# A change to a kernel

A Trainium2 kernel in raw Bass. Each change is traced through the code before it is run; then its result is given, and at the end why.

## The inputs

From the reference program:

~~~python
D_MODEL = 1024
BATCH = 1
SEQ = 128
DEPTH = 2
DEC_BATCH = 1
DEC_SEQ = 128
PAST_LEN = 128
GRID_W = 64
EPS = 1e-6
MIN_GATE = 1e-30
ROPE_BASE = 10000.0
Q_BLOCK = 128
H_DA = 8
DA_QK = 32
DA_V = 64
H_RET = 4
RET_DK = 64
RET_DV = 64
RET_CHUNK = 64
H_HG = 4
HG_DK = 64
HG_DV = 64
HG_CHUNK = 16
D_DA_QK = H_DA * 2 * DA_QK
D_DA_V = H_DA * DA_V
D_RET_QK = H_RET * RET_DK
D_RET_V = H_RET * RET_DV
D_HG_K = H_HG * HG_DK
D_HG_V = H_HG * HG_DV
IN_SPLITS = (D_DA_QK, D_DA_QK, D_DA_V,
             D_RET_QK, D_RET_QK, D_RET_V, D_RET_V,
             D_HG_K, D_HG_K, D_HG_K, D_HG_V, D_HG_V)
D_IN = 2 * D_DA_QK + D_DA_V + 2 * D_RET_QK + 2 * D_RET_V + 3 * D_HG_K + 2 * D_HG_V
D_MIX = D_DA_V + D_RET_V + D_HG_V
N_EXPERTS = 16
N_GROUPS = 4
EXPERTS_PER_GROUP = 4
TOP_K = 2
D_EXPERT = 512
MASKED_SCORE = -2.0
kernel_name = "hybrid_diffusion_prefix_step"
~~~

The reference program's inputs, by name, type and shape:

~~~text
x_prompt: float32 [1, 128, 1024]
x_sample: float32 [1, 128, 1024]
cache_k: float32 [1, 2, 128, 8, 2, 32]
cache_v: float32 [1, 2, 128, 8, 64]
state_ret: float32 [1, 2, 2, 4, 64, 64]
state_hgrn: float32 [1, 2, 2, 4, 64, 64]
c: float32 [1, 1024]
c_ctx: float32 [1024]
w_in: float32 [2, 1024, 3840]
w_out: float32 [2, 1024, 1024]
w_ada: float32 [2, 1024, 6144]
b_ada: float32 [2, 6144]
norm_mix: float32 [2, 1024]
norm_ffn: float32 [2, 1024]
da_qnorm: float32 [2, 32]
da_knorm: float32 [2, 32]
da_lambda: float32 [2, 4, 32]
da_subln: float32 [2, 64]
ret_decay: float32 [2, 2, 4]
ret_norm: float32 [2, 64]
hg_lb: float32 [2, 256]
hg_norm: float32 [2, 64]
w_router: float32 [1024, 16]
router_bias: float32 [16]
w_gate: float32 [2, 16, 1024, 512]
w_up: float32 [2, 16, 1024, 512]
w_down: float32 [2, 16, 512, 1024]
~~~

## The kernel

This version passes the check below. Parts that the changes do not touch are left out, as marked.

~~~python
import itertools
import math
from contextlib import ExitStack
import numpy as np
import concourse.bass as bass
from concourse import mybir
from concourse.alu_op_type import AluOpType as ALU
P = 128
D = 1024
KC = D // P
L = 2
NG = 2
D_IN = 3840
NH, DQ, DV = 8, 32, 64
HR, DR = 4, 64
NE, DE = 16, 512
KE = DE // P
SLOTS = 64
# ... lines 19 to 21 left out
RING = 8
N_SLOTS = 14
HOME = {"eP": 8, "wT": 9, "qc": 10, "ra": 11, "kd": 12, "late": 13}
# ... lines 25 to 29 left out
KH = KC // 2
BLK = 512
# ... lines 32 to 43 left out
def host_constants():
# ... lines 45 to 68 left out
    c["slot"] = np.tile(np.arange(SLOTS)[None], (P, 1))
# ... lines 70 to 75 left out
class Ledger:
# ... lines 77 to 88 left out
    def value(self, sem, where, n, cum, turn):
# ... lines 90 to 96 left out
        if t("T0"):
            rounds = turn if where[0] == "T" else cum[l + (where[0] == "A")]
# ... lines 99 to 102 left out
class Counts:
# ... lines 104 to 106 left out
        self.last = None
# ... lines 108 to 116 left out
    def before(self, sem, l=None):
        return self.value(sem, f"L{self.l if l is None else l}", 0)
    def of(self, *label, l=None):
        return self.sem(self.find(label, l)[0])
    def at(self, *label, l=None):
        return self.value(*self.find(label, l))
    def makes(self, *label):
        self.last = (label[0], *self.led.made(label[0], label))
        return self.sem(label[0])
    def last_value(self):
        return self.value(*self.last)
    def claim(self, b):
        where, n = self.led.made(f"bank{b}_claim")
        t = self.led.totals
        for w in SECTIONS:
            t[(f"bank{b}_free", w)] = t.get((f"bank{b}_full", w), 0)
        return self.value(f"bank{b}_free", where, n - 1)
    def fills(self, b, *label):
        self.led.made(f"bank{b}_full", label)
        return self.sem(f"bank{b}_full")
    def freed(self, read, *label):
        sem, where, n = self.find(read)
        sem = sem.replace("_full", "_free")
        if label:
            self.led.found[((where, self.led.turn) if where[0] == "T" else where, *label)] = (sem, where, n)
        self.last = (sem, where, n)
        return self.sem(sem)
    def bank(self, *read):
        return int(self.find(read)[0][4])
# ... lines 146 to 151 left out
def build(nc, io, known, final=False):
# ... lines 153 to 159 left out
    with ExitStack() as ctx:
        sems = {}
        def S(name):
            if name not in sems:
                sems[name] = ctx.enter_context(nc.semaphore(name))
            return sems[name]
        def sb(name, *shape):
            return ctx.enter_context(nc.sbuf_tensor(name, [P, *shape], f32))
        ps = ctx.enter_context(nc.psum_tensor("ps", [P, 8, BLK], f32))
# ... lines 169 to 172 left out
        hnT = sb("hnT", KC, NG * P)
        modX, modG = sb("modX", BLK), sb("modG", BLK)
        modTs = sb("modT", L, 4, KC, NG)
        C = {}
# ... lines 177 to 182 left out
        condT, silT, sile = sb("condT", NG, KC), sb("silT", KC, 32), sb("sile", NG, KC)
# ... lines 184 to 188 left out
        nrmTs = part(mods, 0, L * 2 * KC).rearrange("p (l a k) -> p l a k", l=L, a=2)
        badaTs = part(mods, L * 2 * KC, L * 4 * KC).rearrange("p (l a k) -> p l a k", l=L, a=4)
# ... lines 191 to 200 left out
        wrt, rbias = C["wrt"].rearrange("p (k e) -> p k e", k=KC), C["rbias"]
# ... lines 202 to 208 left out
        sq, late = sb("sq", D), sb("late", 4 * BLK + 64)
        t1, nsq = part(late, 0, D), part(late, D, BLK)
        rt = part(late, 3 * BLK, 14 * NG * NE).rearrange("p (i g e) -> p i g e", i=14, g=NG)
        stat = part(late, 4 * BLK - 64, NG * 64).rearrange("p (g n) -> p g n", g=NG)
        xy = sb("xy", 2, HR, NG * P)
        X, Y = xy[:, 0], xy[:, 1]
        fa = sb("fa", 2 * HR * NG * P)
        F = fa[:, 0:HR * NG * P].rearrange("p (h t) -> p h t", h=HR)
        A = fa[:, HR * NG * P:2 * HR * NG * P].rearrange("p (g h t) -> p g h t", g=NG, h=HR)
# ... lines 218 to 227 left out
        gt, seatno = sb("gt", NG, NE), sb("seatno", NG, NE)
        need = sb("need", 8)
# ... lines 230 to 240 left out
        seat, seatG, picked_token, seatT1 = (by_group(pf[:, 4 * D + i * NG * P:4 * D + (i + 1) * NG * P]) for i in range(4))
# ... lines 242 to 249 left out
        zeros = zero[:].bitcast(mybir.dt.bfloat16)
        def flat_slot(s):
            if s < RING:
                return ring[:, s].rearrange("p k n -> p (k n)")
            return (eP[:, 1], wT[:].rearrange("p a n -> p (a n)"), home_qc[:], home_ra[:], home_kd[:], late[:, 0:4 * BLK])[s - RING]
        kept = {"e0": eP[:, 0], "e1": eP[:, 1], "wT": flat_slot(HOME["wT"]), "kc": home_kc[:], "es": home_es[:],
                "hn": hnT[:].rearrange("p k t -> p (k t)"), "xy": xy[:].rearrange("p a h t -> p (a h t)"), "fa": fa[:]}
        def by_k(s, n):
            return flat_slot(s)[:, 0:KH * n].rearrange("p (k n) -> p k n", n=n)
        def tok(g):
            return slice(g * P, (g + 1) * P)
# ... lines 261 to 268 left out
        def passes(g):
            return (0,) if g == 0 else (0, 1)
        def eslot(g, p):
            return 0 if g == 0 else 1 - p
        gates_out = ap["gates"]
# ... lines 274 to 280 stand in the diff
        block = ctx.enter_context(nc.Block())
        def one(i):
            return slice(i, i + 1)
        def count_of_rounds(e, i):
            e.sem_inc(S("rounds_seen"), 1)
            return e.value_load(roundsi[0:1, one(i)], min_val=0, max_val=4 * L)
        @block.sync
        def _(sp):
# ... lines 289 to 291 left out
            for s in range(N_SLOTS):
                sp.sem_inc(c.makes(f"slot{s}_used"), 1)
            def load(dst_cols, src, s=None):
                if s is None:
                    s = n_loads[0] % RING
                    n_loads[0] += 1
                where, n = led.made(f"slot{s}_load")
                t = led.totals
                for w in SECTIONS:
                    t[(f"slot{s}_used", w)] = t.get((f"slot{s}_load", w), 0)
                sp.wait_ge(S(f"slot{s}_used"), c.value(f"slot{s}_used", where, n - 1))
                sp.dma_start(dst_cols(s), src).then_inc(S(f"slot{s}_loaded"), 16)
            def load_ada(l, what, k):
                wide = lambda s: ring[:, s:s + 1].rearrange("p o k n -> p o (k n)").rearrange("p o (v n) -> p o v n", v=2)
                a, b = ADA[what]
                load(wide, w_ada[:, one(l), k, a:b + 1:b - a])
            for l in range(L):
# ... lines 309 to 312 left out
                def first_loads(*labels, slots):
                    for label in labels:
                        sp.wait_ge(c.of(*label), c.at(*label))
                        sp.sem_inc(S("homes_seen"), 1)
                    led.where = f"T{l}"
                    for s in slots:
                        if s in FIRST_OF_TURN:
                            load(flat_slot, experts[FIRST_OF_TURN.index(s), 0], s)
                            led.made(f"slot{s}_load", n=TURNS // 2 - 1)
                        else:
                            load(flat_slot, experts[0, TURN_ORDER[l].index(s)], s)
                            led.made(f"slot{s}_load", n=TURNS - 1)
                    led.where = f"L{l}"
                def keep(home, *labels):
                    for label in labels:
# ... lines 328 to 336 stand in the diff
                        sp.wait_ge(S(f"{home}_spent"), c.cum[l])
# ... lines 338 to 343 stand in the diff
                    if l and name == "f":
                        for step in IN_CHANGE:
                            load_ada(*step)
                    for step in itertools.islice(steps, behind):
                        load_ada(*step)
                keep("fa", ("hkd",))
                for step in steps:
# ... lines 351 to 356 left out
                first_loads(slots=TURN_ORDER[l][1:5])
                keep("e0", ("wPT", 1, 1, 1))
                keep("wT", ("dao", 1, 1))
                first_loads(("ro", 1), slots=(HOME["ra"], HOME["kd"]))
                first_loads(slots=TURN_ORDER[l][7:9])
                keep("xy", ("x1", 1))
                first_loads(slots=TURN_ORDER[l][9:])
                keep("kc", ("hstate",))
                keep("hn", ("rows", 1, 1))
                sp.wait_ge(S("rounds"), l + 2)
                first_loads(slots=(HOME["late"],))
                keep("es", ("mixed", 0), ("mixed", 1), ("stored",), ("stored_state",))
                led.where = f"T{l}"
                until = sp.alloc_register(f"pairs_until{l}")
                def turn_load(s, at, nth, uses):
                    sp.wait_ge(S(f"slot{s}_used"), led.value(f"slot{s}_used", f"T{l}", 0, c.cum, 0) + uses)
                    sp.dma_start(flat_slot(s), experts[nth, at].rearrange("i p m -> p (i m)")).then_inc(S(f"slot{s}_loaded"), 16)
                pairs = TURNS // 2
                with sp.Fori(pairs * c.cum[l] if l else 0, until) as q:
                    odd = sp.snap(q % pairs * 2 + 1)
                    even = sp.snap((q + 1) % pairs * 2)
# ... lines 378 to 383 left out
                    sp.wait_ge(S("blocks"), l + 2)
# ... lines 385 to 391 left out
        def _(pe):
            c = Counts(led, S)
            led.where = "start"
            n_slots, n_tr, owed = [0], [0], []
            def mm(*a, **k):
                ins = nc.tensor.matmul(*a, **k)
                return ins
            def pay(ins):
                if owed:
                    s = owed.pop(0)
                    ins.then_inc(S(f"{s}_spent" if s in KEPT else f"slot{s}_used"), 1)
                return ins
            def slot(s=None):
                if s is None:
                    s = n_slots[0] % RING
                    n_slots[0] += 1
                pe.wait_ge(S(f"slot{s}_loaded"), c.loads(s))
                return s
            def sweep(out, lhs, rhs, n, free_group=False):
                for k in range(n):
                    last = mm(out, lhs(k), rhs(k), start=(k == 0), stop=(k == n - 1), skip_group_check=free_group)
                    if k < n - 1:
                        pay(last)
                return last
            def step_pattern(i, d):
                return C["tri"][:, (2 * i + d) * P:(2 * i + d + 1) * P]
            def bank_of_transposes(label, sources, b=None):
# ... lines 419 to 421 left out
                pe.wait_ge(S(f"bank{b}_free"), c.claim(b))
                for i, src in enumerate(sources):
                    last = nc.tensor.transpose(ps[:, b, i * P:(i + 1) * P], src, C["ident"][:])
# ... lines 425 to 432 left out
            def stream_zeros(b, n):
                for _ in range(n):
                    mm(ps[:, b, :], zeros[:, 0:P], zeros[:, 0:BLK], start=True, stop=True, skip_group_check=True)
            def claim_for_norm():
                b = (0, 3)[n_tr[0] % 2]
                n_tr[0] += 1
                pe.wait_ge(S(f"bank{b}_free"), c.claim(b))
                return b
            def normalized_group(stage, factors, g, ahead=None, first=None):
                xv = xs[:, g].rearrange("p (k q) -> p k q", k=KC)
                for h in range(2):
# ... lines 444 to 448 left out
                        last = nc.tensor.transpose(ps[:, b, k * P:(k + 1) * P], xv[:, KH * h + k, :], C["ident"][:])
                        if k < KH - 1:
                            pay(last)
                    last.then_inc(c.fills(b, stage + "T", g, h), 1)
            def copied_group(stage, g):
                for h in range(2):
                    pe.wait_ge(c.of(stage + "S", g, h), c.at(stage + "S", g, h))
            for b in range(8):
                pe.sem_inc(c.makes(f"bank{b}_free"), 1)
            pe.wait_ge(c.of("silT"), c.at("silT"))
            ada_done = [0, 0]
            def ada_step(l, what, k):
                b = 1
                if k == 0:
                    pe.wait_ge(S(f"bank{b}_free"), c.claim(b))
                s = slot()
                cols = ring[:, s].rearrange("p k n -> p (k n)")
                for j in range(4):
                    last = mm(ps[32 * j:32 * j + 32, b, :], silT[:, k, :], cols[:, j * BLK:(j + 1) * BLK], start=(k == 0), stop=(k == KC - 1))
                    if not (k == KC - 1 and j == 3):
                        pay(last)
                owed.append(s)
                if k == KC - 1:
                    last.then_inc(c.fills(b, "ada", l, what), 1)
# ... lines 473 to 477 left out
            for l in range(L):
# ... lines 479 to 481 left out
                def modulation_by_feature(l, norm, b=0):
                    pe.wait_ge(c.of("modX", l, norm), c.at("modX", l, norm))
                    pe.wait_ge(S(f"bank{b}_free"), c.claim(b))
                    for k in range(KH):
                        last = nc.tensor.transpose(ps[:, b, k * P:(k + 1) * P], modX[:, k * P:(k + 1) * P], C["ident"][:])
                        if k < KH - 1:
                            pay(last)
                    last.then_inc(c.fills(b, "modT", l, norm), 1)
# ... lines 490 to 506 stand in the diff
                    label = ("hn1S", g, half) if l else (f"hn1S{g}", half)
                    pe.wait_ge(c.of(*label), c.at(*label))
                turn_of_banks = itertools.cycle((2, 3, 0))
                def next_bank():
                    b = next(turn_of_banks)
                    pe.wait_ge(S(f"bank{b}_free"), c.claim(b))
                    return b
                def by_head(name, p, ss):
                    b = next_bank()
                    for hl in range(2):
                        h = 2 * p + hl
                        for k in range(KC):
                            for d in range(2):
                                col = 64 * h + 256 * d
                                last = mm(ps[64 * d:64 * d + 64, b, 256 * hl:256 * (hl + 1)], by_k(ss[k // KH], 512)[:, k % KH, col:col + 64], hnT[:, k, :], start=(k == 0), stop=(k == KC - 1), skip_group_check=True)
                                if not (hl and k == KC - 1 and d):
                                    pay(last)
                    last.then_inc(c.fills(b, "projP", name, p), 1)
                    if p:
                        owed.extend(ss)
                def by_head_and_group(name, p, ss, b):
                    for g in range(NG):
                        if l and g:
                            normalized_group("hn1", "xn1", 1)
                        for hl in range(2):
                            h = 2 * p + hl
                            for k in range(KC):
                                if not hl and not k % KH:
                                    wait_for_input(g, k // KH)
                                for d in range(2):
                                    col = 64 * h + 256 * d
                                    last = mm(ps[64 * d:64 * d + 64, b, 256 * hl + P * g:256 * hl + P * (g + 1)], by_k(ss[k // KH], 512)[:, k % KH, col:col + 64], hnT[:, k, tok(g)], start=(k == 0), stop=(k == KC - 1), skip_group_check=True)
                                    if not (g and hl and k == KC - 1 and d):
                                        pay(last)
                    last.then_inc(c.fills(b, "projP", name, p), 1)
                def queries_by_head_pair(ss):
# ... lines 543 to 548 left out
                    last.then_inc(c.fills(b, "projP", "q"), 1)
                    owed.extend(ss)
                def by_head_pair(a, hp, ss, b=None):
                    b = next_bank() if b is None else b
                    for k in range(KC):
                        col = 256 * a + P * hp
# ... lines 555 to 622 left out
                def da_scores(g, p):
# ... lines 624 to 630 left out
                    for mi in range(nm):
                        m = p * nm + mi
                        for j in range(4):
# ... lines 634 to 636 left out
                            if mi == nm - 1:
                                last.then_inc(c.fills(4 + j, "score", g, p, j), 1)
# ... lines 639 to 644 left out
                def da_values(g, p):
# ... lines 646 to 656 left out
                    last.then_inc(c.fills(b, "dao", g, p), 1)
                def ret_scores(g):
                    for hl in range(2):
                        pe.wait_ge(S(f"bank{4 + 2 * g + hl}_free"), c.claim(4 + 2 * g + hl))
                    pe.wait_ge(c.of("projS", "r", 0), c.at("projS", "r", 0))
                    pe.wait_ge(c.of("projS", "r", 1), c.at("projS", "r", 1))
                    for hp in range(2):
                        for hl in range(2):
                            q = slice(64 * hl, 64 * hl + 64)
                            last = mm(ps[:, 4 + 2 * g + hl, hp * P:(hp + 1) * P], rkT[q, hp, tok(g)], rqT[q, hp, tok(g)], start=True, stop=True)
                            if hp:
                                last.then_inc(c.fills(4 + 2 * g + hl, "rS", g, hl), 1)
                def ret_values(g):
# ... lines 670 to 674 left out
                    for h in range(HR):
                        to = ps[:, b, h * DR:(h + 1) * DR]
                        last = mm(to, rA[:, g, h, :], proj[:, g, T_RV + h * DR:T_RV + (h + 1) * DR], start=True, stop=not g)
                        if g:
                            for d in range(2):
                                last = mm(to, rqi[:, d, h // 2, :], s0r[:, d, h, :], start=False, stop=(d == 1))
                    last.then_inc(c.fills(b, "ro", g), 1)
                blocks = {}
                def open_block(name):
                    blocks[name] = [slot(RING), slot(RING + 1)] if name == "f" else [slot(), slot()]
# ... lines 685 to 696 stand in the diff
                ada_behind("q")
                ss = open_block("a")
                b = by_token("a", 0, 0, ss)
                by_token("a", 0, 1, ss, b)
                b = by_token("a", 1, 0, ss)
# ... lines 702 to 770 left out
                def out_of(n, g):
                    ss = out_slots[n // 2]
                    b = 4 + 2 * (n % 2) + g
                    pe.wait_ge(S(f"bank{b}_free"), c.claim(b))
                    last = sweep(ps[:, b, 0:256], lambda k: hnT[:, k, tok(g)], lambda k: by_k(ss[k // KH], BLK)[:, k % KH, 256 * (n % 2):256 * (n % 2 + 1)], KC)
                    last.then_inc(c.fills(b, "out", n, g), 1)
# ... lines 777 to 787 left out
                copied_group("mix", 1)
                out_of(0, 1)
                out_of(1, 1)
                normalized_group("hn2", "xn2", 0)
                end_state(1, "h", T_GI)
# ... lines 793 to 800 stand in the diff
                for b in range(4, 8):
                    pe.wait_ge(S(f"bank{b}_free"), c.claim(b))
                    mm(ps[:, b, :], zeros[:, 0:P], zeros[:, 0:BLK], start=True, stop=False, skip_group_check=True)
                scores(1).then_inc(c.fills(2, "router"), 1)
                def row_bank(g, h):
                    bank_of_transposes(("rows", g, h), [hnT[:, 4 * h + k, g * P:(g + 1) * P] for k in range(4)])
# ... lines 807 to 811 left out
                pe.wait_ge(S("bank2_free"), c.claim(2))
# ... lines 813 to 819 left out
                last.then_inc(c.fills(2, "ahead"), 1)
# ... lines 821 to 823 left out
                pe.wait_ge(S("bank0_free"), c.claim(0))
                stream_zeros(0, 5)
                mm(ps[:, 0, :], zeros[:, 0:P], zeros[:, 0:BLK], start=True, stop=True).then_inc(c.fills(0, "idle"), 1)
                mm(ps[:, 0, :], zeros[:, 0:P], zeros[:, 0:BLK], start=True, stop=True).then_inc(S("bank0_free"), 1)
                pe.wait_ge(S("rounds"), l + 2)
                c.cum[l + 1] = count_of_rounds(pe, l + 1)
                with pe.Fori(c.cum[l], c.cum[l + 1]) as r:
# ... lines 831 to 833 left out
                    def gather():
                        led.turn = 0
                        pe.wait_ge(c.of("seat", 0), c.at("seat", 0))
                        for half in range(2):
                            pe.wait_ge(S(f"bank{half}_free"), c.claim(half))
# ... lines 839 to 843 left out
                            last.then_inc(c.fills(half, "xT", half), 1)
# ... lines 845 to 934 left out
        def _(dve):
            c = Counts(led, S)
            led.where = "start"
            tt, ts, stt = v.tensor_tensor, v.tensor_scalar, v.scalar_tensor_tensor
            step = ["dve_step"]
            def st(ins, *label):
                ins.then_inc(c.makes(*(label or (step[0],))), 1)
                dve.wait_ge(S(c.last[0]), c.last_value())
            def red(out, in_, op=ALU.add):
                return v.tensor_reduce(out=out, in_=in_, axis=AX, op=op)
            def cols(a, g, n, h=HR):
# ... lines 946 to 948 left out
            st(v.tensor_copy(roundsi[:], roundsf[:]), "rounds")
# ... lines 950 to 960 left out
            for l in range(L):
                c.l = l
                led.where = f"L{l}"
                modT = modTs[:, l]
                def normed(stage, g):
                    dve.wait_ge(c.of(stage + "r", g), c.at(stage + "r", g))
                    for h in range(2):
                        half = slice(h * BLK, (h + 1) * BLK)
                        st(ts(xs[:, g, half], x[:, g, half], stat[:, g, 2:3], None, ALU.mult), stage, g, h)
                def modulation_by_feature(l, norm):
                    dve.wait_ge(c.of("modT", l, norm), c.at("modT", l, norm))
                    b = c.bank("modT", l, norm)
                    strips = ps[:, b].rearrange("p (k j r) -> p j k r", k=KH, j=4)
                    for a in range(2):
                        at = 2 * norm + a
                        ins = tt(modTs[:, l, at].rearrange("p (h k) g -> p h k g", h=2), strips[:, 2 * a:2 * a + 2, :, 0:NG],
                                 badaTs[:, l, at].rearrange("p (h k o) -> p h k o", h=2, o=1).broadcast_to([P, 2, KH, NG]), ALU.add)
                    ins.then_inc(c.freed(("modT", l, norm)), 1)
                    dve.wait_ge(S(c.last[0]), c.last_value())
                    st(stt(out=modTs[:, l, 2 * norm + 1], in0=modTs[:, l, 2 * norm + 1], scalar=1.0, in1=nrmTs[:, l, norm].rearrange("p (k o) -> p k o", o=1).broadcast_to([P, KC, NG]), op0=ALU.add, op1=ALU.mult), "modS", l, norm)
# ... lines 981 to 983 left out
                def shifted(stage, a, halves):
                    dve.wait_ge(c.of("modS", l, a, l=l - (a == 0)), c.at("modS", l, a, l=l - (a == 0)))
                    for g, h in halves:
                        dve.wait_ge(c.of(stage + "T", g, h), c.at(stage + "T", g, h))
                        b = c.bank(stage + "T", g, h)
                        for k in range(4):
                            kc = 4 * h + k
                            ins = ts(hnT[:, kc, tok(g)], ps[:, b, k * P:(k + 1) * P], modT[:, 2 * a + 1, kc, one(g)], modT[:, 2 * a, kc, one(g)], ALU.mult, ALU.add)
                        ins.then_inc(c.freed((stage + "T", g, h), stage + "S", g, h), 1)
                        dve.wait_ge(S(c.last[0]), c.last_value())
                if l == 0:
                    for h in range(2):
                        dve.wait_ge(c.of("hn1T", 0, h), c.at("hn1T", 0, h))
                        b = c.bank("hn1T", 0, h)
                        v.tensor_copy(hnT[:, KH * h:KH * (h + 1), 0:P], ps[:, b].rearrange("p (k t) -> p k t", k=KH)).then_inc(c.freed(("hn1T", 0, h)), 1)
                        dve.wait_ge(S(c.last[0]), c.last_value())
                    dve.wait_ge(c.of("mod_dma"), c.at("mod_dma"))
                    bound = t1[:, 0:HR]
# ... lines 1002 to 1012 stand in the diff
                    for l_ in range(L):
                        st(tt(lbin[:, l_], lbin[:, l_], t1[:, HR:2 * HR], ALU.mult))
                    st(tt(bound, lbin[:, 0], lbin[:, 1], ALU.add))
                    st(tt(lbt[:, 0], lbin[:, 0], lbin[:, 0], ALU.subtract))
                    st(tt(lbt[:, 1], bound, lbin[:, 0], ALU.subtract))
                    st(ts(oml[:].rearrange("p l h -> p (l h)"), lbt[:].rearrange("p l h -> p (l h)"), -1.0, 1.0, ALU.mult, ALU.add))
# ... lines 1019 to 1049 left out
                def gates(p):
                    E, R = e2[:, p], F[:, 2 * p:2 * p + 2, :].rearrange("p h t -> p (h t)")
                    dve.wait_ge(c.of("projP", "f", p), c.at("projP", "f", p))
                    b = c.bank("projP", "f", p)
                    ts(E, ps[:, b], -80.0, None, ALU.max).then_inc(c.freed(("projP", "f", p), "zc", p), 1)
                    dve.wait_ge(S(c.last[0]), c.last_value())
# ... lines 1056 to 1067 left out
                def queries():
                    E = e2[:, 0]
# ... lines 1070 to 1073 left out
                    for to, at in ((Y, 0), (X, 64)):
                        for hl in range(2):
                            q = slice(64 * hl, 64 * hl + 64)
                            ins = tt(to[at:at + 64].rearrange("p (hp hl) t -> p hl hp t", hl=2)[:, hl], dhd(ps[q, b]), dhd(E[q]), ALU.mult)
# ... lines 1078 to 1095 left out
                    v.tensor_copy(proj[:, g, T_OF[name]:T_OF[name] + BLK], ps[:, b]).then_inc(c.freed(("projP", name, g), "projS", name, g), 1)
# ... lines 1097 to 1128 left out
                def merged(g):
                    dve.wait_ge(c.of("hY", g, NLV), c.at("hY", g, NLV))
                    first, second = (Y, X) if g else (X, Y)
# ... lines 1132 to 1140 left out
                def normed_maps(g):
                    both = both_of(g)
# ... lines 1143 to 1147 left out
                def rotated_maps(g):
                    both = both_of(g)
# ... lines 1150 to 1158 left out
                def group_norm(read, n, w, g, at, base):
# ... lines 1160 to 1168 left out
                    ins = tt(out, out, w[:].rearrange("p (o d) -> p o d", o=1).broadcast_to([P, n, 64]), ALU.mult)
                    return ins, out
                def da_norm(g, p, *label):
                    n = 8 // (1 + g)
                    ins, _ = group_norm(("dao", g, p), n, subln, g, 16 + 4 * p, 256 * p)
                    st(ins, *label)
                def gated_norm(name, w, g, at, base, col, *label):
                    ins, out = group_norm((name, g), HR, w, g, at, base)
# ... lines 1177 to 1191 left out
                def differences(g, p):
# ... lines 1193 to 1199 left out
                    for hd in range(n // 2):
                        i0 = 2 * hd
                        first, second = (eP[:, s, i * nk * P:(i + 1) * nk * P] for i in (i0, i0 + 1))
# ... lines 1203 to 1279 left out
                def first_residual(n, g):
# ... lines 1281 to 1283 left out
                    tt(t1[:, 0:256], ps[:, 4 + 2 * (n % 2) + g, 0:256], gbuf1[:, g, sl], ALU.mult).then_inc(c.freed(("out", n, g)), 1)
                    dve.wait_ge(S(c.last[0]), c.last_value())
# ... lines 1286 to 1323 left out
                first_best(rt[:, 9], "rank16", NE, rt[:, 10], rt[:, 11])
                st(stt(out=rt[:, 9], in0=rt[:, 10], scalar=-1e30, in1=rt[:, 9], op0=ALU.mult, op1=ALU.add))
                first_best(rt[:, 9], "rank16", NE, rt[:, 12], rt[:, 11])
                st(tt(rt[:, 13], rt[:, 10], rt[:, 12], ALU.add), "picks", 0)
                st(tt(rt[:, 10], rt[:, 13], sc, ALU.mult))
                st(red(stat[:, 0, 0:NG], rt[:, 10]))
                st(v.reciprocal(stat[:, 0, 2:4], stat[:, 0, 0:NG]))
# ... lines 1331 to 1343 stand in the diff
                        first = seatno[:, g, 0:2].rearrange("p (e o) -> p e o", o=1).broadcast_to([P, 2, SLOTS])
                        st(tt(seat[:, g].rearrange("p (e s) -> p e s", e=2), C["slot"][:].rearrange("p (o s) -> p o s", o=1).broadcast_to([P, 2, SLOTS]), first, ALU.is_equal), "seat", g - 1)
                def gated_seats(t, to, *label):
                    for g in range(NG):
                        for e in range(2):
# ... lines 1349 to 1357 left out
                with dve.Fori(c.cum[l], c.cum[l + 1]) as r:
# ... lines 1359 to 1371 left out
                    both = ps[:, c.bank("seatT")]
# ... lines 1373 to 1376 left out
                    v.tensor_copy(seatT[1], by_group(both[:, NG * P:2 * NG * P])).then_inc(c.freed(("seatT",), "seatTs"), 1)
                    dve.wait_ge(S(c.last[0]), c.last_value())
                    for t in range(TURNS):
# ... lines 1380 to 1383 left out
                        if t == TURNS - 1:
                            ts(seatno[:], seatno[:], -float(SLOTS), None, ALU.add).then_inc(S("later_seats"), 1)
# ... lines 1386 to 1390 left out
                        tt(gs, ps[:, 2], ge, ALU.mult).then_inc(c.freed(("gu", 0)), 1)
                        dve.wait_ge(S(c.last[0]), c.last_value())
                        dve.wait_ge(c.of("gu", 1), c.at("gu", 1))
                        tt(act, ps[:, 3], gs, ALU.mult).then_inc(c.freed(("gu", 1), "act"), 1)
                        dve.wait_ge(S(c.last[0]), c.last_value())
# ... lines 1396 to 1416 left out
        def _(acte):
            c = Counts(led, S)
            led.where = "start"
            def st(ins, *label):
                ins.then_inc(c.makes(*(label or (step[0],))), 1)
                acte.wait_ge(S(c.last[0]), c.last_value())
            act_ = nc.scalar.activation
            step = ["act_step"]
# ... lines 1425 to 1430 left out
            def evac(read, out, *label, fn=None):
                acte.wait_ge(c.of(*read), c.at(*read))
                b = c.bank(*read)
                src = ps[:, b]
                (nc.scalar.copy(out, src) if fn is None else fn(src)).then_inc(c.freed(read, *label), 1)
                acte.wait_ge(S(c.last[0]), c.last_value())
            nc.scalar.preload_act_table_set("natural_log_exp_and_others")
            for name in ("stored", "mixed", "x2"):
                acte.sem_inc(c.makes(name), 1)
# ... lines 1440 to 1444 left out
            for l in range(L):
                c.l = l
                led.where = f"L{l}"
                modT = modTs[:, l]
# ... lines 1449 to 1471 left out
                def modulation(l, what, norm):
                    if l and not norm:
                        acte.wait_ge(c.of("modT", 0, 1), c.at("modT", 0, 1))
                    evac(("ada", l, what), modX[:], "modX", l, norm)
                def shifted(stage, a):
                    acte.wait_ge(c.of("modS", l, a, l=l - (a == 0)), c.at("modS", l, a, l=l - (a == 0)))
                    for h in (1,):
                        acte.wait_ge(c.of(stage + "T", 1, h), c.at(stage + "T", 1, h))
                        b = c.bank(stage + "T", 1, h)
                        for k in range(4):
                            kc = 4 * h + k
                            ins = act_(hnT[:, kc, P:2 * P], ps[:, b, k * P:(k + 1) * P], AF.Identity, bias=modT[:, 2 * a, kc, 1:2], scale=modT[:, 2 * a + 1, kc, 1:2])
                        ins.then_inc(c.freed((stage + "T", 1, h), stage + "S", 1, h), 1)
                        acte.wait_ge(S(c.last[0]), c.last_value())
# ... lines 1486 to 1497 stand in the diff
                    led.found[(led.where, "lbe")] = led.found[(led.where, "lbe", L - 1)]
                else:
                    shifted("hn1", 0)
                def gate_rows(l):
                    if l:
                        acte.wait_ge(c.of("gates_out", l=0), c.at("gates_out", l=0))
                    evac(("ada", l, "g"), modG[:], "gate_rows", l)
# ... lines 1505 to 1546 left out
                def exponentials(g, p):
# ... lines 1548 to 1550 left out
                    for j in range(4):
                        for mi in range(nm):
                            i = mi * 4 + j
                            ins = ex_(eP[:, s, i * nk * P:(i + 1) * nk * P], ps[:, 4 + j, mi * nk * P:(mi + 1) * nk * P], DQ ** -0.5, bias=neg[:, i:i + 1], accum_out=sums[:, i:i + 1])
# ... lines 1555 to 1656 left out
        def _(pool):
# ... lines 1658 to 1710 left out
            for l in range(L):
# ... lines 1712 to 1723 left out
                if not l:
                    pool.wait_ge(c.of("projP", "f", 0), c.at("projP", "f", 0))
                    pool.dma_start(C["later"][:], ap["later"]).then_inc(S("later_dma"), 16)
# ... lines 1727 to 1734 left out
                pool.sem_inc(c.makes("hT", 0), 1)
# ... lines 1736 to 1751 left out
                for a in range(2):
                    for h in range(2):
                        row = 32 * (2 * a + h)
                        pool.dma_start(modG[row:row + NG, :], ap["b_ada"][one(l), (2 + 3 * a) * D + h * BLK:(2 + 3 * a) * D + (h + 1) * BLK].broadcast_to([NG, BLK]), accum_op=ALU.add).then_inc(S("bias"), 16)
                led.made("bias", ("bias",), 64)
                pool.wait_ge(c.of("bias"), c.at("bias"))
# ... lines 1758 to 1763 left out
                for g in range(NG):
                    pool.wait_ge(c.of("hM", g), c.at("hM", g))
                    pool.sem_inc(S("homes_free"), 1)
                gate_rows(l, 0, gbuf1, "gate1")
# ... lines 1768 to 1774 stand in the diff
    bada = np.asarray(inputs["b_ada"]).reshape(L, 6, KC, P)
    lb = np.asarray(inputs["hg_lb"]).reshape(L, HR, DR).transpose(2, 0, 1)
    packs = {"begin": ("ident",)}
    packs["later"] = tuple(n for n in consts if n not in packs["begin"])
    out = {"cond": np.concatenate([by_part(inputs["c_ctx"]), by_part(inputs["c"])], 1)}
    out["mods"] = np.concatenate([np.stack([feature(inputs["norm_mix"]), feature(inputs["norm_ffn"])], 2).reshape(P, -1),
                                  bada[:, (0, 1, 3, 4)].transpose(3, 0, 1, 2).reshape(P, -1),
# ... lines 1782 to 1788 left out
    ret = np.asarray(inputs["state_ret"])[0].reshape(L, 2, HR // 2, 2, DR, DR)
    out["s0r"] = ret.transpose(0, 3, 4, 1, 2, 5).reshape(L, P, 2, HR // 2, DR)
    return {n: np.ascontiguousarray(a, dtype=np.float32) for n, a in out.items()}, packs
def laid_out(inputs):
    halves = lambda a, k: a.reshape(*a.shape[:-2], 2, k, P, a.shape[-1]).swapaxes(-3, -2)
    w_in = np.asarray(inputs["w_in"])
# ... lines 1795 to 1800 stand in the diff
_OUTS = [("o_yp", (1, P, D)), ("o_ys", (1, P, D)), ("o_k", (1, L, P, NH, 2, DQ)), ("o_v", (1, L, P, NH, DV)),
         ("o_ret", (1, L, 2, HR, DR, DR)), ("o_hg", (1, L, 2, HR, DR, DR))]
def kernel(**inputs):
    import concourse.bacc as bacc
    from concourse.bass_utils import run_bass_kernel_spmd
    weights = laid_out(inputs)
# ... lines 1807 to 1827 left out
~~~

## The check

Each version is built for the chip and then run in the instruction-level simulator with its race detector on. The run must end, and the outputs must be finite and agree with the reference within bounds. A version can fail by a data race, a semaphore race, a deadlock, NaN or inf, wrong values, a read of memory that it has not written, or a refusal by the build. The simulator fills memory that was never written with NaN and refuses most reads of bytes that still belong to an earlier tile. The race detector takes semaphore waits and drains, with what follows from them, as order. Queue order serves between TensorE's matmuls and transposes, except in the row-tile case below; on another engine it does not order a compute instruction's write after an earlier compute instruction's read, whatever the distance. It also counts as data races, when nothing orders them, two engines on one PSUM bank and 32-partition quadrant, reads included; two matmuls from different row tiles of one tiling mode into one bank and quadrant; and two Pool instructions in which different Q7 cores both read or both write the same 16 partitions, the cores being counted from each operand's start partition. A wait on an engine's compute instruction covers its earlier compute instructions. Most reads of SBUF or PSUM bytes last written under another tensor's name are refused, padding included.

## Change 1, to the kernel above

~~~diff
--- before.py
+++ after.py
@@ -274,7 +274,6 @@
         rows_out = [ap[f"token_rows{l}"] for l in range(L)]
         w_ada = ap["w_ada"].rearrange("l (p k) (v n) -> p l k v n", k=KC, n=D)
         ADA = {"x": (0, 1), "g": (2, 5), "y": (3, 4)}
-        EARLY = [(0, "x", k) for k in range(KC)]
         IN_CHANGE = [(1, "g", k) for k in range(AT_CHANGE)]
         LATER = [[(0, "g", k) for k in range(KC)] + [(0, "y", k) for k in range(KC)] + [(1, "x", k) for k in range(KC)],
                  [(1, "g", k) for k in range(AT_CHANGE, KC)] + [(1, "y", k) for k in range(KC)]]
@@ -328,9 +327,8 @@
                         sp.wait_ge(c.of(*label), c.at(*label))
                         sp.sem_inc(S("homes_seen"), 1)
                     sp.dma_start(kept[home], experts[KEPT.index(home), TURN_LOADS - 1]).then_inc(S(f"{home}_kept"), 16)
-                if l == 0:
-                    for step in EARLY:
-                        load_ada(*step)
+                def load_early(half, i):
+                    load(flat_slot, ap["w_early"][KC // 2 * half + i])
                 steps = iter(LATER[l])
                 if l:
                     for home in ("wT", "e1"):
@@ -338,6 +336,9 @@
                         sp.sem_inc(S("homes_seen"), 1)
                 for (name, col, n), behind in zip(IN_BLOCKS, ADA_BEHIND[l]):
                     for r in range(2):
+                        if not l and name == "f":
+                            for i in range(KC // 2):
+                                load_early(r, i)
                         size = P * KH * n
                         at = D * IN_AT[name] + r * size
                         load(lambda s: flat_slot(s)[:, 0:KH * n], ap["w_in"][l, at:at + size].rearrange("(p m) -> p m", p=P), RING + r if name == "f" else None)
@@ -490,17 +491,37 @@
                 def at_change(b):
                     for step in IN_CHANGE:
                         ada_step(*step)
+                def early_step(half, i):
+                    b = (1, 5)[half]
+                    if not i:
+                        pe.wait_ge(S(f"bank{b}_free"), c.claim(b))
+                    s = slot()
+                    cols = flat_slot(s)
+                    for j in range(4):
+                        last = mm(ps[32 * j:32 * j + 32, b, :], silT[:, 2 * i + j // 2, :], cols[:, j * BLK:(j + 1) * BLK], start=(i == 0), stop=(i == KC // 2 - 1))
+                        if not (i == KC // 2 - 1 and j == 3):
+                            pay(last)
+                    owed.append(s)
+                    if i == KC // 2 - 1:
+                        last.then_inc(c.fills(b, "early", half), 1)
+                def early_modulation(half):
+                    b = (1, 5)[half]
+                    pe.wait_ge(c.of("modX", 0, 0, half), c.at("modX", 0, 0, half))
+                    pe.wait_ge(S(f"bank{b}_free"), c.claim(b))
+                    for k in range(KH):
+                        last = nc.tensor.transpose(ps[:, b, k * P:(k + 1) * P], modX[:, k * P:(k + 1) * P], C["ident"][:])
+                        if k < KH - 1:
+                            pay(last)
+                    last.then_inc(c.fills(b, "modT", 0, 0, half), 1)
                 if l == 0:
                     b = claim_for_norm()
-                    for step in EARLY[0:5]:
-                        ada_step(*step)
+                    for i in range(KC // 2):
+                        early_step(0, i)
                         stream_zeros(b, 3)
                     pe.wait_ge(c.of("begin_dma"), c.at("begin_dma"))
                     normalized_group("hn1", "xn1", 0, first=b)
                     normalized_group("hn1", "xn1", 1)
-                    for step in EARLY[5:]:
-                        ada_step(*step)
-                    modulation_by_feature(0, 0)
+                    early_modulation(0)
                 else:
                     normalized_group("hn1", "xn1", 0, at_change)
                 def wait_for_input(g, half):
@@ -685,12 +706,39 @@
                     return blocks[name]
                 def ada_behind(name):
                     ada_steps(ADA_BEHIND[l]["fqabirvs".index(name)])
+                def first_block(half, s, banks):
+                    for p in range(2):
+                        for hl in range(2):
+                            h = 2 * p + hl
+                            for g in range(NG):
+                                if not p and not hl:
+                                    wait_for_input(g, half)
+                                for k in range(KH):
+                                    for d in range(2):
+                                        col = 64 * h + 256 * d
+                                        last = mm(ps[64 * d:64 * d + 64, banks[p], 256 * hl + P * g:256 * hl + P * (g + 1)], by_k(s, 512)[:, k, col:col + 64], hnT[:, KH * half + k, tok(g)], start=False, stop=(half == 1 and k == KH - 1), skip_group_check=True)
+                                        if not (half and hl and g and k == KH - 1 and d):
+                                            pay(last)
+                            if not half and h < 2:
+                                early_step(1, 2 * h)
+                                early_step(1, 2 * h + 1)
+                            elif not half and h == 2:
+                                early_modulation(1)
+                        if half:
+                            last.then_inc(c.fills(banks[p], "projP", "f", p), 1)
+                    owed.append(s)
                 b = next_bank()
                 if not l:
-                    stream_zeros(b, 5)
-                ss = open_block("f")
-                by_head_and_group("f", 0, ss, b)
-                by_head("f", 1, ss)
+                    banks = (b, next_bank())
+                    stream_zeros(b, 2)
+                    for b in banks:
+                        mm(ps[:, b, :], zeros[:, 0:P], zeros[:, 0:BLK], start=True, stop=False, skip_group_check=True)
+                    first_block(0, slot(RING), banks)
+                    first_block(1, slot(RING + 1), banks)
+                else:
+                    ss = open_block("f")
+                    by_head_and_group("f", 0, ss, b)
+                    by_head("f", 1, ss)
                 ada_behind("f")
                 ss = open_block("q")
                 queries_by_head_pair(ss)
@@ -793,8 +841,13 @@
                 out_of(2, 1)
                 out_of(3, 1)
                 def scores(g):
-                    copied_group("hn2", g)
-                    return sweep(ps[:, 2, g * NE:(g + 1) * NE], lambda k: hnT[:, k, tok(g)], lambda k: wrt[:, k, :], KC)
+                    for k in range(KC):
+                        if k % KH == 0:
+                            pe.wait_ge(c.of("hn2S", g, k // KH), c.at("hn2S", g, k // KH))
+                        last = mm(ps[:, 2, g * NE:(g + 1) * NE], hnT[:, k, tok(g)], wrt[:, k, :], start=(k == 0), stop=(k == KC - 1))
+                        if k < KC - 1:
+                            pay(last)
+                    return last
                 pe.wait_ge(S("bank2_free"), c.claim(2))
                 scores(0)
                 normalized_group("hn2", "xn2", 1, lambda b: stream_zeros(b, 9))
@@ -1002,11 +1055,18 @@
                     st(tt(bound, lbin[:, 0], lbin[:, 1], ALU.max))
                     for l_ in range(L):
                         st(tt(lbt[:, l_], lbin[:, l_], bound, ALU.subtract), "lbd", l_)
-                    modulation_by_feature(0, 0)
-                    for k in range(KC):
-                        ins = ts(hnT[:, k, 0:P], hnT[:, k, 0:P], modT[:, 1, k, 0:1], modT[:, 0, k, 0:1], ALU.mult, ALU.add)
-                        if k % KH == KH - 1:
-                            ins.then_inc(c.makes("hn1S0", k // KH), 1)
+                    for half in range(2):
+                        dve.wait_ge(c.of("modT", 0, 0, half), c.at("modT", 0, 0, half))
+                        strips = ps[:, c.bank("modT", 0, 0, half)].rearrange("p (k j r) -> p j k r", k=KH, j=4)
+                        hk = slice(KH * half, KH * (half + 1))
+                        both = modTs[:, 0, 0:2, hk]
+                        st(tt(both, strips[:, 0:2, :, 0:NG], badaTs[:, 0, 0:2, hk].rearrange("p a (k o) -> p a k o", o=1).broadcast_to([P, 2, KH, NG]), ALU.add))
+                        tt(both, both, strips[:, 2:4, :, 0:NG], ALU.add).then_inc(c.freed(("modT", 0, 0, half)), 1)
+                        dve.wait_ge(S(c.last[0]), c.last_value())
+                        st(stt(out=modTs[:, 0, 1, hk], in0=modTs[:, 0, 1, hk], scalar=1.0, in1=nrmTs[:, 0, 0, hk].rearrange("p (k o) -> p k o", o=1).broadcast_to([P, KH, NG]), op0=ALU.add, op1=ALU.mult), "modS", 0, 0, half)
+                        for k in range(KH * half, KH * (half + 1)):
+                            ins = ts(hnT[:, k, 0:P], hnT[:, k, 0:P], modT[:, 1, k, 0:1], modT[:, 0, k, 0:1], ALU.mult, ALU.add)
+                        ins.then_inc(c.makes("hn1S0", half), 1)
                     dve.wait_ge(c.of("lbe"), c.at("lbe"))
                     st(tt(bound, lbin[:, 0], lbin[:, 1], ALU.add))
                     st(v.reciprocal(t1[:, HR:2 * HR], bound))
@@ -1331,13 +1391,13 @@
                 st(tt(gt[:], rt[:, 10], stat[:, 0, 2:4].rearrange("p (g o) -> p g o", o=1).broadcast_to([P, NG, NE]), ALU.mult))
                 st(ts(rt[:, 9], rt[:, 13], -FAR, FAR, ALU.mult, ALU.add))
                 dve.wait_ge(c.of("ahead"), c.at("ahead"))
-                st(tt(seatno[:], rt[:, 9], ps[:, 2, 0:NG * NE].rearrange("p (g e) -> p g e", g=NG), ALU.add))
-                red(need[:, 0:1], ps[:, 2, 2 * NE:3 * NE], ALU.max).then_inc(c.freed(("ahead",)), 1)
-                dve.wait_ge(S(c.last[0]), c.last_value())
+                st(red(need[:, 0:1], ps[:, 2, 2 * NE:3 * NE], ALU.max))
                 n_over = NG * P // SLOTS
                 st(tt(need[:, 1:1 + n_over], C["over"][:], need[:, 0:1].broadcast_to([P, n_over]), ALU.is_lt))
                 st(red(need[:, 6:7], need[:, 1:1 + n_over]))
                 st(tt(roundsi[:, one(l + 1)], need[:, 6:7], roundsf[:, one(l)], ALU.add), "rounds")
+                tt(seatno[:], rt[:, 9], ps[:, 2, 0:NG * NE].rearrange("p (g e) -> p g e", g=NG), ALU.add).then_inc(c.freed(("ahead",)), 1)
+                dve.wait_ge(S(c.last[0]), c.last_value())
                 modulation_later = l + 1 < L
                 def seats():
                     for g in range(NG):
@@ -1486,12 +1546,14 @@
                 if l == 0:
                     for h in range(2):
                         evac(("hn1T", 1, h), None, fn=lambda src: nc.scalar.copy(hnT[:, KH * h:KH * (h + 1), P:2 * P], src.rearrange("p (k t) -> p k t", k=KH)))
-                    modulation(0, "x", 0)
-                    acte.wait_ge(c.of("modS", 0, 0), c.at("modS", 0, 0))
-                    for k in range(KC):
-                        ins = act_(hnT[:, k, P:2 * P], hnT[:, k, P:2 * P], AF.Identity, bias=modT[:, 0, k, 1:2], scale=modT[:, 1, k, 1:2])
-                        if k % KH == KH - 1:
-                            ins.then_inc(c.makes("hn1S1", k // KH), 1)
+                    for half in range(2):
+                        if half:
+                            acte.wait_ge(c.of("modT", 0, 0, 0), c.at("modT", 0, 0, 0))
+                        evac(("early", half), modX[:], "modX", 0, 0, half)
+                        acte.wait_ge(c.of("modS", 0, 0, half), c.at("modS", 0, 0, half))
+                        for k in range(KH * half, KH * (half + 1)):
+                            ins = act_(hnT[:, k, P:2 * P], hnT[:, k, P:2 * P], AF.Identity, bias=modT[:, 0, k, 1:2], scale=modT[:, 1, k, 1:2])
+                        ins.then_inc(c.makes("hn1S1", half), 1)
                     acte.wait_ge(c.of("lbd", L - 1), c.at("lbd", L - 1))
                     for l_ in range(L):
                         st(ex_(lbin[:, l_], lbt[:, l_]), "lbe", l_)
@@ -1768,7 +1830,7 @@
             rows_of_turns(L - 1)
             second_residual(L - 1)
     return dict(led.count), dict(led.found)
-_INS = ["x_prompt", "x_sample", "w_in", "w_out", "w_ada", "b_ada", "w_experts"]
+_INS = ["x_prompt", "x_sample", "w_in", "w_out", "w_ada", "w_early", "b_ada", "w_experts"]
 def packed(inputs, consts):
     by_part = lambda a: np.asarray(a).reshape(P, -1)
     feature = lambda a: np.asarray(a).reshape(L, KC, P).transpose(2, 0, 1)
@@ -1795,6 +1857,8 @@
     out = {"w_in": np.concatenate([halves(w_in[:, :, col:col + n], KH).reshape(L, -1) for _, col, n in IN_BLOCKS], 1)}
     w_out = np.asarray(inputs["w_out"]).reshape(L, D, 2, BLK).transpose(0, 2, 1, 3)
     out["w_out"] = halves(w_out, KH).reshape(L, 2, 2, P, KH * BLK)
+    first = np.asarray(inputs["w_ada"])[0].reshape(P, KC // 2, 2, 6, 2, BLK)[:, :, :, 0:2]
+    out["w_early"] = first.transpose(4, 1, 0, 2, 3, 5).reshape(KC, P, 4 * BLK)
     by_turn = lambda n, k: halves(np.asarray(inputs[n]), k).reshape(L, TURNS, 2, 2, P, 4 * BLK).swapaxes(2, 3)
     out["w_experts"] = np.stack([by_turn("w_gate", KH), by_turn("w_up", KH), by_turn("w_down", KE // 2)], 2).reshape(L, TURNS * TURN_LOADS, P, 4 * BLK)
     return {n: np.ascontiguousarray(a, dtype=np.float32) for n, a in out.items()}
~~~

### Trace

1. The hunks in order.
- SP: `EARLY` goes. `load_early(half, i)` loads `w_early` rows through ring slots, four before each half of block "f" at l=0.
- PE: `early_step` and `early_modulation` use banks 1 and 5, with labels "early", "modX 0 0 half" and "modT 0 0 half".
- PE: `first_block` keeps both "f" banks open over the two halves at l=0.
- PE: `scores` waits for "hn2S" half by half.
- DVE: the l=0 modulation is done per half into `modTs` and `hnT`.
- DVE: in the router, the `seatno` add moves behind "rounds"; bank 2 is now freed by that add.
- ACT: modX and the group-1 hnT scaling are done per half.
- Host: `w_early` joins `_INS` and `laid_out`.

2. Layout of `w_early`. `reshape(P, 4, 2, 6, 2, BLK)[:, :, :, 0:2]` then `transpose(4,1,0,2,3,5)` gives (half, i, p, q, v, 512), reshaped to (8, 128, 2048). `flat_slot(s)` of a ring slot holds 2048 columns, so shapes agree. Column strip j is 2q+v, and `silT[:, 2 * i + j // 2, :]` takes k = 2i+q. Strips 0 and 1 therefore carry shift and scale for even k, and strips 2 and 3 for odd k. DVE adds `strips[:, 0:2]` and then `strips[:, 2:4]`, which is the full sum. How `build` binds `_INS` to arrays is left out.

3. Do SP and PE agree on slots? SP at l=0: early rows 0 to 3 in slots 0 to 3, w_in half 0 in slot 8, early rows 4 to 7 in slots 4 to 7, w_in half 1 in slot 9. PE: `early_step(0, 0..3)` takes slots 0 to 3, `slot(RING)` is 8, `early_step(1, 0..3)` inside `first_block(0, ...)` takes 4 to 7, then `slot(RING + 1)` is 9. The orders match. Each slot is appended to `owed` after its last matmul and paid by a later one. The instructions that carry a fill (i=3, j=3, and the last of each p in half 1) skip `pay`.

4. Could PE, ACT and DVE wait in a circle? PE fills bank 1, then makes the four hn1T fills, then waits modX half 0. ACT evacuates hn1T 1 0 and 1 1, then "early" 0. DVE takes hn1T 0 0 and 0 1, then modT half 0, then makes modS half 0 and hn1S0 half 0. ACT makes hn1S1 half 0. PE then runs h=0 with early rows 4 and 5, h=1 with 6 and 7, and at h=2 waits modX half 1. ACT reaches it after `wait_ge(c.of("modT", 0, 0, 0), ...)`, already passed. DVE's half 1 then lets `first_block(1, ...)` go. No cycle appears, and the modT wait also protects modX from overwriting before its transposes.

5. PSUM in `first_block`. `turn_of_banks` gives 2 and 3. One start=True zero matmul of 128 partitions by 512 columns per bank clears and sets the bits and writes zeros. The Trainium skill's PSUM page says a matmul without `first_mm` adds where the bit is set, so the start=False matmuls accumulate from zero over both halves. Early work uses bank 5, so it does not clear these bits. Its four quadrants j each start at i=0; zero regions are per bank and quadrant, so they are independent.

6. DVE operands: each `tt` has one PSUM and one SBUF input, which is legal. `both` is [128, 2, 4, 2], as are the strips slices and the broadcast bias. DVE's half 1 writes kc 4 to 7 while ACT reads kc 0 to 3 of `modT`: disjoint bytes. PE's reads of hnT half 0 are likewise disjoint from the writes to half 1. Chained operations wait through `st` or `wait_ge(S(c.last[0]), ...)`.

7. `scores` waits at k=0 and k=4 for the two halves before the matmuls that read them. Both are passed by the end, so `row_bank` after `scores(1)` stays covered. Closed.

8. The router move. New DVE order: `red(need[:, 0:1], ...)`, two small operations, `st(tt(roundsi...), "rounds")`, then `tt(seatno[:], rt[:, 9], ps[:, 2, 0:NG * NE]..., ALU.add)`. Does anyone take "rounds" as leave to reuse something that `seatno` still reads? Bank 2 is safe: its free count now comes from the moved add, and PE's next use must claim it. The other operand is `rt[:, 9]`.

9. Where is `rt`? `rt = part(late, 3 * BLK, 14 * NG * NE)` starts at column 1536 of `late` and has 448 columns. Index 9 covers 1536+288 to 1536+320, that is 1824 to 1856. `flat_slot(13)` is `late[:, 0:4 * BLK]`, columns 0 to 2048, which includes those bytes.

10. Who writes slot 13? SP: `sp.wait_ge(S("rounds"), l + 2)` and then `first_loads(slots=(HOME["late"],))`. No label is passed, and both branches of `first_loads` issue `load(flat_slot, ...)` with a DMA over all 2048 columns. Take l=0. The start-up copy to `roundsi` makes "rounds" 1, and the router's `roundsi` add makes it 2. SP waits for 2, so it is released by the add that now comes before `seatno`.

11. Does another SP wait cover the read? `load` waits for `slot13_used`, which SP increments at the start and PE's slot payments raise afterwards; DVE's `seatno` add does not. Before that, `keep("hn", ("rows", 1, 1))` follows row transposes or their evacuation, which do not depend on `seatno`. Nothing printed orders the DMA write of columns 1824 to 1856 after the DVE read. Before the change, `seatno` and its wait came ahead of "rounds", so the same SP wait covered it.

12. Could delay save it? DVE issues the add soon after "rounds", and the Trainium skill's DMA page gives about 0.6 µs first-byte latency for HWDGE, so the values probably survive. The check asks for order by semaphore, and there is none. The pair is a read by DVE and a DMA write to the same SBUF bytes.

13. Weighing: the early-modulation pipeline closes on slots, banks, shapes and waits. The one fault found is the moved `seatno` add, whose `rt[:, 9]` read in `late` is unordered with the expert load into slot 13, at layer 0 already and on every schedule. The forecast is a data race report there.

Verdict before the run: it fails with a data race (chance of passing: 6 in 100).

### Result

The version failed with a data race.

~~~text
RaceCondition: Single-core race (core 0)
WRITE(late) without proper synchronization with prior op READ(late) which is DVE instruction #318, but this WRITE is only synchronized with DVE instructions through #317. The current op is SDMA packets on HWDGE queue of SP (qSPDynamicHW) engines 0,1,2,3,4,5,6,7,8,9,10,11,12,13,14,15 (#70 on engine 0).
Prior Instruction I-5749 : DVE TensorTensor wait:S[rounds]>=2 out=[dt.float32@seatno_set:[[32, 128], [1, 32]]] in=[dt.float32@late_set+1824:[[2112, 128], [1, 32]], dt.float32@ps_set+1024:[[4096, 128], [1, 32]]] op=AluOpType.add  update:S[bank2_free]++1
Current Instruction I-219 :  SP DMACopy wait:S[slot13_used]>=1 out=[dt.float32@late_set:[[2112, 128], [1, 2048]]] in=[dt.float32@in_w_experts_set+3145728:[[2048, 128], [1, 2048]]] queue=qSPDynamicHW mode=Copy oob_is_err=True cce_op=AluOpType.bypass single_packet=False ant_dge_precooked=True  update:S[slot13_loaded]+=16
~~~

## Trying a fix

Steps 8 to 12 found this: I-5749 is the moved `seatno` add, its `late_set+1824` is `rt[:, 9]`, and I-219 is the slot 13 load. Building the masked term in `seatno` itself removes the late read and keeps "rounds" early.

~~~diff
--- before.py
+++ after.py
@@ -1390,5 +1390,5 @@
                 st(v.reciprocal(stat[:, 0, 2:4], stat[:, 0, 0:NG]))
                 st(tt(gt[:], rt[:, 10], stat[:, 0, 2:4].rearrange("p (g o) -> p g o", o=1).broadcast_to([P, NG, NE]), ALU.mult))
-                st(ts(rt[:, 9], rt[:, 13], -FAR, FAR, ALU.mult, ALU.add))
+                st(ts(seatno[:], rt[:, 13], -FAR, FAR, ALU.mult, ALU.add))
                 dve.wait_ge(c.of("ahead"), c.at("ahead"))
                 st(red(need[:, 0:1], ps[:, 2, 2 * NE:3 * NE], ALU.max))
@@ -1397,5 +1397,5 @@
                 st(red(need[:, 6:7], need[:, 1:1 + n_over]))
                 st(tt(roundsi[:, one(l + 1)], need[:, 6:7], roundsf[:, one(l)], ALU.add), "rounds")
-                tt(seatno[:], rt[:, 9], ps[:, 2, 0:NG * NE].rearrange("p (g e) -> p g e", g=NG), ALU.add).then_inc(c.freed(("ahead",)), 1)
+                tt(seatno[:], seatno[:], ps[:, 2, 0:NG * NE].rearrange("p (g e) -> p g e", g=NG), ALU.add).then_inc(c.freed(("ahead",)), 1)
                 dve.wait_ge(S(c.last[0]), c.last_value())
                 modulation_later = l + 1 < L
~~~

The last printed DVE read of `rt` in the router is now the `ts` over `rt[:, 13]`, which completes before "rounds", so the wait of SP covers it. The sum keeps its operands and order, and no semaphore count or space changes. `seatno` is written slightly earlier; at layer 1 its layer 0 readers, some likely in left-out lines, should be long finished. A second fault hidden in the early modulation is the larger risk. Chance of passing: 86 in 100.

The patched version passed the check.

The run confirms that the race is gone and that the check reports no other one; the patched version was not run on a chip. The patch cures the fault: the moved add no longer reads `late`, and no order is added. It gives up no part of the change, only writes `seatno` before the "ahead" wait. That layer 0 readers of `seatno` are finished by then rests partly on left-out lines, as the forecast says. No other printed place needs mending.

## Why change 1 failed

A semaphore wait on an engine's compute instruction covers that instruction and its earlier compute instructions, not a later one; the check's own rules say so. Before the change the `seatno` add stood ahead of "rounds", so SP's wait covered its read of `late` as well.

On a chip the order is missing too. The Trainium skill's overview calls unsynchronised access to the same memory a real hazard, and here a DVE read races a DMA. Its DMA page gives about 0.6 µs first-byte latency for HWDGE, so the read likely comes first as a rule; whether values would ever be spoiled is not run.

The trace in hindsight. Steps 8 to 11 decided it, and they hold: the operand `rt[:, 9]`, its place in `late`, and the "rounds" wait that frees SP one add too early. The trace's end columns 1856 and 2048 are exclusive bounds, and they fit the message. That PE raises `slot13_used` for this slot, in step 11, and how `_INS` is bound, in step 2, rest on left-out lines, as does step 4's "hn1T" order in part. The failing run settles the race only; the patched version keeps the early-modulation code unchanged and passes, which closes the doubts of steps 2 to 6 under the check.

To carry over. When an instruction is moved past a semaphore increment, list every buffer it reads or writes and every waiter on that semaphore, and see what else still orders each pair; a view such as `rt` may lie inside a buffer that a DMA overwrites once the count is reached.
